# A change to a kernel

A Trainium2 kernel in Tile. Each change is traced through the code before it is run; then its result is given, and at the end why.

## The inputs

From the reference program:

~~~python
D_MODEL = 1024
BATCH = 1
SEQ = 1024
DEPTH = 1
GRID_W = 64
CTX_LEN = 256
ATT_HEADS = 16
ATT_KV_HEADS = 4
ATT_HEAD_DIM = 64
ATT_GROUP = ATT_HEADS // ATT_KV_HEADS
WINDOW = 128
ATT_BLOCK = 128
ROPE_BASE = 10000.0
ATT_SCALE = ATT_HEAD_DIM ** -0.5
ML_HEADS = 4
ML_QK_DIM = 128
ML_V_DIM = 256
ML_CHUNK = 128
D_FF = 2816
CONV_W = 3
EPS = 1e-6
NEG_INF = -1e30
ATT_Q_W = ATT_HEADS * ATT_HEAD_DIM
ATT_KV_W = ATT_KV_HEADS * ATT_HEAD_DIM
ML_QK_W = ML_HEADS * ML_QK_DIM
ML_V_W = ML_HEADS * ML_V_DIM
ML_GATE_W = 2 * 2 * ML_HEADS
IN_SPLITS = (ATT_Q_W, ATT_KV_W, ATT_KV_W, ML_QK_W, ML_QK_W, ML_V_W, ML_V_W, ML_GATE_W, D_MODEL, D_MODEL)
IN_W = ATT_Q_W + 2 * ATT_KV_W + 2 * ML_QK_W + 2 * ML_V_W + ML_GATE_W + 2 * D_MODEL
kernel_name = "hybrid_mlstm_swa_dit_layer"
_drawn_inputs = setup_inputs
def setup_inputs(seed: int = 0) -> dict:
    key = jax.random.key(seed)
    ks = jax.random.split(key, 24)
    f32 = jnp.float32
    def nrm(k, shape, scale):
        return jax.random.normal(k, shape, f32) * scale
    gate_offset = jnp.array([0.0, 3.0], f32).reshape(1, 1, 2, 1)
    return {
        "x": nrm(ks[0], (BATCH, SEQ, D_MODEL), 1.0),
        "c": nrm(ks[1], (BATCH, D_MODEL), 1.0),
        "ctx": nrm(ks[2], (BATCH, CTX_LEN, D_MODEL), 1.0),
        "c_ctx": nrm(ks[3], (D_MODEL,), 1.0),
        "w_mod": nrm(ks[4], (DEPTH, D_MODEL, 6 * D_MODEL), 0.5 * D_MODEL ** -0.5),
        "b_mod": nrm(ks[5], (DEPTH, 6 * D_MODEL), 0.02),
        "norm1_w": 1.0 + nrm(ks[6], (DEPTH, D_MODEL), 0.02),
        "w_in": nrm(ks[7], (DEPTH, D_MODEL, IN_W), D_MODEL ** -0.5),
        "q_norm_w": 1.0 + nrm(ks[8], (DEPTH, ATT_HEAD_DIM), 0.02),
        "k_norm_w": 1.0 + nrm(ks[9], (DEPTH, ATT_HEAD_DIM), 0.02),
        "attn_sink": nrm(ks[10], (DEPTH, ATT_HEADS), 0.5),
        "ml_gate_b": gate_offset + nrm(ks[11], (DEPTH, 2, 2, ML_HEADS), 0.3),
        "ml_norm_w": 1.0 + nrm(ks[12], (DEPTH, ML_V_W), 0.02),
        "w_branch_att": nrm(ks[13], (DEPTH, ATT_Q_W, D_MODEL), ATT_Q_W ** -0.5),
        "w_branch_ml": nrm(ks[14], (DEPTH, ML_V_W, D_MODEL), ML_V_W ** -0.5),
        "w_out": nrm(ks[15], (DEPTH, D_MODEL, D_MODEL), D_MODEL ** -0.5),
        "norm2_w": 1.0 + nrm(ks[16], (DEPTH, D_MODEL), 0.02),
        "w_up": nrm(ks[17], (DEPTH, D_MODEL, 2 * D_FF), D_MODEL ** -0.5),
        "conv_w": nrm(ks[18], (DEPTH, CONV_W, 2 * D_FF), CONV_W ** -0.5),
        "conv_b": nrm(ks[19], (DEPTH, 2 * D_FF), 0.02),
        "w_down": nrm(ks[20], (DEPTH, D_FF, D_MODEL), D_FF ** -0.5),
    }
def setup_inputs(seed=0):
    import zlib
    import numpy as np
    out = dict(_drawn_inputs(seed))
    spreads = {}
    factors = {'ctx': 4.151,
     'b_mod': 2.872,
     'norm1_w': 8.0,
     'q_norm_w': 8.0,
     'k_norm_w': 8.0,
     'attn_sink': 8.0,
     'ml_norm_w': 33.067,
     'norm2_w': 8.0,
     'conv_b': 8.0}
    for name, (base, spread) in spreads.items():
        noise = np.random.default_rng([zlib.crc32(name.encode()), seed]).standard_normal(out[name].shape)
        drawn = base * np.exp(spread * noise) if base else spread * noise
        out[name] = jnp.asarray(drawn.astype(out[name].dtype))
    for name, factor in factors.items():
        out[name] = (out[name] * factor).astype(out[name].dtype)
    return out
~~~

## The kernel

This version passes the check below. Parts that the changes do not touch are left out, as marked.

~~~python
import math
from contextlib import ExitStack, nullcontext
import concourse.bass as bass
import concourse.tile as tile
from concourse import mybir
from concourse._compat import with_exitstack
F32 = mybir.dt.float32
F32R = mybir.dt.float32r
AF = mybir.ActivationFunctionType
ALU = mybir.AluOpType
AX = mybir.AxisListType
PSUM = bass.MemoryType.PSUM
DRAM = bass.MemoryType.DRAM
P = 128
D = 1024
L = 1024
NCTX = 256
NT = NCTX + L
KT = D // P
NB = L // P
NCB = NCTX // P
NBLK = NT // P
HD = 64
# ... lines 24 to 33 left out
class Ctx:
    pass
def copy_act(nc, out, in_, scale=1.0):
    return nc.scalar.activation(out, in_, AF.Copy, scale=scale)
def split_from(nc, hi, lo, src, both=False):
# ... lines 39 to 41 left out
class Weights:
    def __init__(self, nc, tc, ctx, width, bufs, raw_bufs, name):
        self.nc = nc
        self.W = width
        self.name = name
        self.n = 0
        self.rp = ctx.enter_context(tc.tile_pool(name=f"{name}_raw", bufs=raw_bufs, reuse_waits="tile"))
        self.hp = ctx.enter_context(tc.tile_pool(name=f"{name}_h", bufs=bufs, reuse_waits="tile"))
        self.lp = ctx.enter_context(tc.tile_pool(name=f"{name}_l", bufs=bufs, reuse_waits="tile"))
    def pair(self, src, n, block=None):
# ... lines 52 to 59 left out
        h, lo = self.halves(i, n)
        self.last = split_from(nc, h, lo, raw)
        return h, lo
    def halves(self, i, n):
        h = self.hp.tile([P, 2, self.W], F32R, tag="h", name=f"{self.name}h{i}")[:, :, :n]
        lo = self.lp.tile([P, 2, self.W], F32R, tag="l", name=f"{self.name}l{i}")[:, :, :n]
        return h, lo
    def load(self, src, n, block=None):
        out = []
        for k2 in range(KT // 2):
            h, lo = self.pair(src[:, 2 * k2 : 2 * k2 + 2, :], n, block)
            for j in range(2):
                out.append((h[:, j], lo[:, j]))
        return out
def mm3(nc, ps, lhs, rhs, ls, rs, start=True, stop=True):
# ... lines 75 to 81 left out
def sl(a, n):
    return slice(a, a + n)
@with_exitstack
def layer_kernel(ctx: ExitStack, tc: tile.TileContext, A: dict, out: bass.AP, dbg=None):
    nc = tc.nc
    dbg = dbg or {}
    cp = ctx.enter_context(tc.tile_pool(name="cp", bufs=1, reuse_waits="tile"))
    dr = ctx.enter_context(tc.tile_pool(name="dr", bufs=1, space=DRAM, reuse_waits="tile"))
    ident = cp.tile([P, P], F32, name="ident")
    nc.sync.dma_start(ident, A["ident"])
# ... lines 92 to 98 left out
    V_C, V_N1, V_N2, V_BM, V_CB, V_CW = 0, 16, 24, 32, 80, 124
    mods = cp.tile([P, 4, KT], F32, name="mods")
    m2 = cp.tile([P, 3, KT], F32, name="m2")
    g_d = [dr.tile([1, D], F32, name=f"g{i}_d") for i in range(2)]
# ... lines 103 to 111 stand in the diff
    hL = [hp.tile([P, L], F32R, name=f"hL{k}") for k in range(KT)]
    hT = list(zip(hH, hL))
    gtile = hp.tile([P, NBLK, 16], F32, name="gtile")
    gb = hp.tile([P, 16], F32, name="gb")
    def mm_tile(name):
        return ps1.tile([P, 512], F32, tag="mm", name=name)
# ... lines 118 to 133 stand in the diff
        at = attention_setup(E, st)
        stage_startup(E, at)
        if "hT" in dbg:
            for k in range(KT):
# ... lines 138 to 143 stand in the diff
    if "sga" in dbg:
        dump(nc, tc, sga_d, dbg["sga"])
        dump(nc, tc, sgm_d, dbg["sgm"])
    if dbg.get("stop") in ("hT", "att"):
        ph1.close()
        psx.close()
        return
    with ExitStack() as st:
        stage_mlstm(E, st)
    if "mlT" in dbg:
        dump(nc, tc, mlT_d, dbg["mlT"])
    ph1.close()
    if dbg.get("stop") == "ml":
        psx.close()
        return
    with ExitStack() as st:
        stage_tail(E, st)
    psx.close()
def dump(nc, tc, src, dst):
    with tc.tile_pool(name="dump", bufs=2, reuse_waits="tile") as dp:
# ... lines 164 to 168 left out
    E.wmod = pool.tile([P, 512], F32, tag="wmod", name=f"wmb{n}", bufs=1)
    E.nc.sync.dma_start(E.wmod, E.A["w_modB"][n // KT][:, n % KT])
def mod_product(E, pool, n, last):
# ... lines 172 to 174 left out
        E.macc = pool.tile([P, 512], F32, tag="macc", name=f"macc{i}", bufs=1)
        E.maccs[i] = E.macc
# ... lines 177 to 183 left out
    if n + 1 < last:
        mod_load(E, pool, n + 1)
def mod_row(E, pool, i, bank=None, row=None):
    nc, q, o, acc = E.nc, i // 2, i % 2 * 4, E.maccs[i]
    ps = E.tp_tile(f"ms{i}") if bank is None else bank
    for j in range(4):
        nc.tensor.matmul(ps[:, j : j + 1], acc[:, j * P : (j + 1) * P], E.expo[:, 0:1], start=True, stop=True)
    b0 = 32 + (2 + q) * KT + o
    nc.vector.scalar_tensor_tensor(
        E.m2[:, q % 3, o : o + 4], ps[:, :4], -2.0, E.vecT[:, b0 : b0 + 4], op0=ALU.mult, op1=ALU.add
    )
    if i in (1, 7):
        pg = E.tp_tile(f"gT{q}") if bank is None else bank[:, P:]
        nc.tensor.transpose(pg[:KT, :P], E.m2[:, 0], E.ident)
        row = (pool.tile([P, 512], F32, tag="wmod", name=f"grow{q}", bufs=1) if row is None else row)[:KT, :P]
        nc.vector.tensor_copy(row, pg[:KT, :P])
        nc.sync.dma_start(E.g_d[q // 3].rearrange("o (k c) -> (o k) c", c=P), row)
def attention_setup(E, st):
# ... lines 202 to 209 stand in the diff
    TA = [ap.tile([P, NB, HD], F32, name=f"TA{i}") for i in range(2)]
    TB = [ap.tile([P, NB, HD], F32, name=f"TB{i}") for i in range(2)]
    def constants():
        nc.sync.dma_start(qw[:, 0], A["q_norm_w"].to_broadcast([P, HD]))
        nc.sync.dma_start(qw[:, 1], A["k_norm_w"].to_broadcast([P, HD]))
    def tables(cs):
# ... lines 216 to 223 stand in the diff
            w1 = qw[:, i, None, 0:32].to_broadcast([P, NB, 32])
            w2 = qw[:, i, None, 32:64].to_broadcast([P, NB, 32])
            nc.gpsimd.tensor_tensor(TA[i][:, :, 0:32], cosb, w1, op=ALU.mult)
            nc.gpsimd.tensor_tensor(TA[i][:, :, 32:64], cosb, w2, op=ALU.mult)
            nc.vector.scalar_tensor_tensor(TB[i][:, :, 0:32], sinb, -1.0, w2, op0=ALU.mult, op1=ALU.mult)
            nc.gpsimd.tensor_tensor(TB[i][:, :, 32:64], sinb, w1, op=ALU.mult)
# ... lines 230 to 236 stand in the diff
    mm_tile, tp_tile, s_tile, wts = E.mm_tile, E.tp_tile, E.s_tile, E.wts
    H = KT // 2
    with ExitStack() as st:
        sp = st.enter_context(tc.tile_pool(name="st1", bufs=1, reuse_waits="tile"))
        wp = st.enter_context(tc.tile_pool(name="stw", bufs=2, reuse_waits="tile"))
        xp = st.enter_context(tc.tile_pool(name="stx", bufs=11, reuse_waits="tile"))
        def block(name):
            return xp.tile([P, D], F32, tag="x", name=name)
        rows = sp.tile([P, 2, P], F32, name="vrows")
        nc.sync.dma_start(rows, A["vecs"].rearrange("(a p) c -> p a c", p=P))
        pv = tp_tile("pv")
        for a in range(2):
            nc.tensor.transpose(pv[:, a * P : (a + 1) * P], rows[:, a], ident)
# ... lines 250 to 254 left out
        ss = sp.tile([P, NBLK], F32, name="ss")
        rs = sp.tile([P, NBLK], F32, name="rs")
        def load(i):
            t = block(f"x{i}")
            src = A["ctx"][i * P : (i + 1) * P] if i < NCB else A["x"][(i - NCB) * P : (i - NCB + 1) * P]
            nc.sync.dma_start(t, src)
            return t
        def norm(i, t, late=None):
            junk = wp.tile([P, D], F32, tag="junk", name=f"xj{i}", bufs=1)
            with ExitStack() as pin:
                if late is not None:
                    pin.enter_context(tc.issue_after(late.ins))
                nc.scalar.activation(junk, t, AF.Square, accum_out=ss[:, i : i + 1])
            nc.gpsimd.tensor_scalar(ss[:, i : i + 1], ss[:, i : i + 1], 1.0 / D, EPS, op0=ALU.mult, op1=ALU.add)
            nc.gpsimd.tensor_tensor(rs[:, i : i + 1], ss[:, i : i + 1], expo[:, 0:1], op=ALU.pow)
            nc.vector.tensor_scalar(t, t, rs[:, i : i + 1], None, op0=ALU.mult)
        pm0 = s_tile("pm0")
        pm = [[pm0[0:2, 0:512], pm0[32:34, 512:1024]], [mm_tile("pm2")[0:2], mm_tile("pm3")[32:34]]]
        bT = vecT[:, 32:48].rearrange("p (s k) -> p s k", s=2)
        def modulation(i):
            mrow = sp.tile([P, 1024], F32, name=f"mrow{i}", tag="mrow")[:2]
            nc.vector.tensor_copy(mrow[:, 0:512], pm[i][0])
            copy_act(nc, mrow[:, 512:1024], pm[i][1])
            pT = tp_tile(f"pmT{i}")
            for j in range(8):
                nc.tensor.transpose(pT[:, 2 * j : 2 * j + 2], mrow[:, j * P : (j + 1) * P], ident[:2, :2])
# ... lines 281 to 293 left out
        def turn_context(k2):
            pt = tp_tile(f"xct{k2}")
# ... lines 296 to 340 left out
        def both(ps, w, n, ks):
# ... lines 342 to 345 left out
        def latent(t, k):
            pt = tp_tile(f"xt{t}_{k}")
            for c in range(4):
                nc.tensor.transpose(pt[:, c * P : (c + 1) * P], X[4 * t + c][:, k * P : (k + 1) * P], ident)
            hi, lo = E.hT[k]
# ... lines 351 to 373 left out
        def context_keys():
            for c in range(NCB):
# ... lines 376 to 384 left out
                with tc.issue_after(behind.ins):
                    nc.vector.tensor_tensor(
                        kv4, ps[:, :256].rearrange("p (h d) -> p h d", d=HD), rstd[:, :, None].to_broadcast([P, NKV, HD]), op=ALU.mult
                    )
                nc.vector.tensor_tensor(kv4, kv4, at.qw[:, 1, None, :].to_broadcast([P, NKV, HD]), op=ALU.mult)
                kk, kl = k_stack(kf, NKV, f"c{c}")
                for src, dst in ((kk, at.KcA), (kl, at.KcB)):
                    pt = tp_tile(f"kct{c}")
                    for h in range(NKV):
                        nc.tensor.transpose(pt[:, h * P : (h + 1) * P], src[:, h * P : (h + 1) * P], ident)
                    copy_act(nc, dst[:, :, c * P : (c + 1) * P], pt.rearrange("p (h t) -> p h t", h=NKV))
        cs = sp.tile([P, NB, HD], F32, name="cs")
        for i in range(4):
            if i % 2:
                ps2 = s_tile(f"cx{i}")
                pcx = [ps2[:, c * 512 : (c + 1) * 512] for c in range(NCB)]
            else:
                pcx = [mm_tile(f"cx{i}_{c}") for c in range(NCB)]
            w = []
            for k in range(0, KT, 2):
                h, lo = wts.pair(A["w_cx"][i][:, k : k + 2, :], 388, block)
                w += [(h[:, j], lo[:, j]) for j in range(2)]
                both(pcx, w + [None] * (KT - len(w)), 388, (k,))
# ... lines 408 to 411 left out
            if i == 2:
                at.tables(cs)
            if i == 0:
                context_keys()
            for c in range(NCB):
# ... lines 417 to 420 left out
                if mk > 0:
                    copy_act(nc, kvx[:, :mk], ps[:, :mk], scale=DQK ** -0.5)
                    nc.sync.dma_start(E.kx_d[c][:, a : a + mk], kvx[:, :mk])
                if mk < mv:
                    nc.vector.tensor_copy(kvx[:, mk:mv], ps[:, mk:mv])
                    nc.sync.dma_start(E.vx_d[c][:, a + mk - 512 : a + mv - 512], kvx[:, mk:mv])
                if mv < 388:
                    nc.vector.tensor_tensor(E.gtile[:, c], ps[:, mv:388], E.gb, op=ALU.add)
# ... lines 429 to 435 stand in the diff
    pp = st.enter_context(tc.tile_pool(name="atp", bufs=4, reuse_waits="tile"))
    fp = st.enter_context(tc.tile_pool(name="atf", bufs=2, reuse_waits="tile"))
    dp = st.enter_context(tc.tile_pool(name="atm", bufs=1, reuse_waits="tile"))
    G = {}
    S1, S2, S3, S4 = {}, {}, {}, {}
    def proj(g, b):
        if b == 0:
            G[g] = dict(
                w=wts.load(A["w_att0"] if g == 0 else A["w_att"][g - 1], 400 if g == 0 else 384),
                KA=kp.tile([P, L], F32R, tag="KA", name=f"KA{g}"),
                KB=kp.tile([P, L], F32R, tag="KB", name=f"KB{g}"),
                V=kp.tile([P, NB, P], F32R, tag="V", name=f"V{g}"),
            )
        n = f"{g}_{b}"
        ps = mm_tile(f"pq{n}")
        wn = 400 if g == 0 else 384
        mm3(nc, ps[:, :wn], hT, G[g]["w"], sl(b * P, P), sl(0, wn))
        if g == 0:
            nc.vector.tensor_tensor(E.gtile[:, NCB + b], ps[:, 384:400], E.gb, op=ALU.add)
        V = G[g]["V"]
        copy_act(nc, V[:, b, 0:HD], ps[:, 320:384])
        nc.vector.tensor_tensor(V[:, b, HD:P], ps[:, 320:384], V[:, b, 0:HD].bitcast(F32), op=ALU.subtract)
        sq = wp.tile([P, 320], F32, tag="sq", name=f"sq{n}", bufs=1)
        nc.scalar.activation(sq, ps[:, :320], AF.Square)
        ss = wp.tile([P, 8], F32, tag="ss", name=f"ss{n}", bufs=6)
        nc.vector.tensor_reduce(ss[:, :5], sq.rearrange("p (h d) -> p h d", d=HD), axis=AX.X, op=ALU.add)
        nc.gpsimd.tensor_scalar(ss[:, :5], ss[:, :5], 1.0 / HD, EPS, op0=ALU.mult, op1=ALU.add)
        nc.gpsimd.tensor_tensor(ss[:, :5], ss[:, :5], expo[:, :5], op=ALU.pow)
        nc.gpsimd.tensor_scalar(ss[:, :4], ss[:, :4], -(HD ** -0.5), 1.0, op0=ALU.mult, op1=ALU.mult)
        qf = wp.tile([P, 320], F32, tag="qf", name=f"qf{n}", bufs=2)
        t2 = wp.tile([P, 320], F32, tag="t2", name=f"t2{n}", bufs=2)
        for i, (o, nh) in enumerate(((0, 4), (256, 1))):
            w = nh * HD
            src = ps[:, o : o + w].rearrange("p (h d) -> p h d", d=HD)
            q3 = qf[:, o : o + w].rearrange("p (h d) -> p h d", d=HD)
            t3 = t2[:, o : o + w].rearrange("p (h d) -> p h d", d=HD)
            def tb(T, a, z):
                return T[:, b, None, a:z].to_broadcast([P, nh, z - a])
            nc.vector.tensor_tensor(q3, src, tb(TA[i], 0, 64), op=ALU.mult)
            nc.vector.tensor_tensor(t3[:, :, 0:32], src[:, :, 32:64], tb(TB[i], 0, 32), op=ALU.mult)
            nc.vector.tensor_tensor(t3[:, :, 32:64], src[:, :, 0:32], tb(TB[i], 32, 64), op=ALU.mult)
        nc.gpsimd.tensor_tensor(qf, qf, t2, op=ALU.add)
        S1[(g, b)] = (qf, ss)
    def stacks(g, b):
        n = f"{g}_{b}"
        qf, ss = S1.pop((g, b))
        kf = wp.tile([P, 2, HD], F32, tag="kf", name=f"kf{n}", bufs=2)
        nc.vector.tensor_scalar(kf, qf[:, None, 256:320].to_broadcast([P, 2, HD]), ss[:, 4:5], None, op0=ALU.mult)
        pt = tp_tile(f"qt{n}")
        for i in range(2):
# ... lines 486 to 502 stand in the diff
        n = f"{g}_{b}"
        QT, ss = S2.pop((g, b))
# ... lines 505 to 540 stand in the diff
        Ps, b0, b1 = S3.pop((g, b))
        nk = b1 - b0 + NCB
        po = mm_tile(f"po{n}")
        parts = []
        def values(kb, prior=None):
            ph, plo = parts[kb]
            v = G[g]["V"][:, b0 + kb] if kb < b1 - b0 else Vc[:, kb - (b1 - b0), g]
            with behind(prior):
                nc.tensor.matmul(po, v, ph, start=kb == 0, stop=False)
                nc.tensor.matmul(po, v, plo, start=False, stop=kb == nk - 1)
# ... lines 551 to 557 stand in the diff
            parts.append((ph, plo))
            if kb >= 2:
                values(kb - 2)
        values(nk - 2)
        values(nk - 1, FILL.products(6))
        o2 = wp.tile([HD, 512], F32, tag="o2", name=f"o2{n}", bufs=1)
        copy_act(nc, o2, po[HD:P])
        nc.vector.tensor_tensor(o2, po[0:HD], o2, op=ALU.add)
        nc.sync.dma_start(
            attT_d[g * 256 : (g + 1) * 256, b * P : (b + 1) * P].rearrange("(h d) t -> d h t", d=HD),
# ... lines 568 to 570 left out
    def behind(prior):
        return nullcontext() if prior is None else tc.issue_after(prior.ins)
    class Filler:
        def __init__(self):
            self.todo = []
        def products(self, n, prior=None):
            last = None
            while self.todo and n:
                with behind(prior):
                    last = self.todo.pop(0)()
                n -= 1
            return last
    FILL = Filler()
    FILL.tile = None
    def filler(n):
# ... lines 586 to 595 left out
        ps = E.fl_tile(f"g{c}_{t}")
        ts = sl(t * 512, 512)
# ... lines 598 to 600 left out
        FILL.todo = [one(i, w, x) for i, (w, x) in enumerate(todo)]
        FILL.tile = c, t, ps
    def filled():
        if not FILL.todo and FILL.tile is None:
            return
        FILL.products(len(FILL.todo))
        c, t, ps = FILL.tile
        FILL.tile = None
        o = fp.tile([P, 512], F32, tag="fo", name=f"fo{c}_{t}", bufs=1)
        copy_act(nc, o, ps)
# ... lines 611 to 613 left out
    seq = [(g, b) for g in range(NKV) for b in range(NB)]
# ... lines 615 to 631 left out
        filled()
        if done < 48:
            mod_product(E, dp, done, 48)
            done += 1
# ... lines 636 to 644 stand in the diff
    mlw = mp.tile([P, 2 * MLH], F32, name="mlw")
    nc.sync.dma_start(mlw, A["ml_norm_w"])
    mlmask = mp.tile([P, 2, P], F32, name="mlmask")
    nc.sync.dma_start(mlmask, A["mlmask"])
# ... lines 649 to 669 left out
    def load_kv(h):
        src, w = A["w_ml"][h], []
        for k2 in range(KT // 2):
            if h == 0 or k2 < KT // 2 - 1:
                hi, lo = wts.pair(src[:, 2 * k2 : 2 * k2 + 2, :], 384)
            else:
                hi, lo = wts.halves(f"kv{h}", 384)
                for j in range(2):
                    raw = bp.tile([P, 512], F32, tag="b512", name=f"wr{h}_{j}")[:, :384]
                    nc.sync.dma_start(raw, src[:, 2 * k2 + j, :])
                    E.wkv = split_from(nc, hi[:, j], lo[:, j], raw, both=True)
            w += [(hi[:, j], lo[:, j]) for j in range(2)]
# ... lines 682 to 703 left out
    def proj_q(h):
# ... lines 705 to 707 left out
        for t in range(2):
            ps = mm_tile(f"q{h}_{t}")
            mm3(nc, ps, w, hT, sl(0, DQK), sl(t * 512, 512))
            qh, ql = b512(f"qh{h}_{t}"), b512(f"ql{h}_{t}")
# ... lines 712 to 714 left out
    def trans_k(h):
        kT = []
        for t in range(2):
            pt = tp_tile(f"kT{h}_{t}")
# ... lines 719 to 734 left out
    def gate_math():
        with ExitStack() as s2:
            gp = s2.enter_context(tc.tile_pool(name="gt", bufs=1, reuse_waits="tile"))
# ... lines 738 to 772 left out
            def to_rows(src, name):
                pt = tp_tile(f"gT{name}")
# ... lines 775 to 811 left out
            pd = tp_tile("gdec")
# ... lines 813 to 825 left out
            for i, (nm, src) in enumerate((("g", g), ("wI", wI), ("wK", wK), ("em", em))):
                nc.tensor.transpose(pcs[:, i * P : (i + 1) * P], nat(src, f"gn{nm}"), ident)
# ... lines 828 to 830 left out
            GC.update(u_d=u_d, dec=dec, col=lambda nm, r: call[:, cols[nm] + r : cols[nm] + r + 1])
# ... lines 832 to 851 left out
    def decays(h, pin):
        with pin:
            for i in range(2):
                for d, _ in orders(h):
# ... lines 856 to 858 left out
                    for c in range(4):
                        nc.scalar.activation(u[:, c], u[:, c], AF.Exp, bias=GC["col"]("g", r0 + c))
    EARLY = 2
    def states(h):
        col, ks, VA = GC["col"], H[h]["k"], H[h]["V"]
        Cs = [None, None]
        CHL = [{}, {}]
        def update(d, i, c):
            r = rowidx(d, h, c)
            nm = f"{h}_{d}_{i}"
            kh = wp.tile([P, DQK], F32R, tag="kwh", name=f"kwh{nm}", bufs=3)
            kl = wp.tile([P, DQK], F32R, tag="kwl", name=f"kwl{nm}", bufs=3)
# ... lines 871 to 877 stand in the diff
                nc.vector.tensor_copy(Cs[d], pd[:, :DVA])
            else:
                nc.vector.scalar_tensor_tensor(
                    Cs[d], Cs[d], GC["dec"][:, r : r + 1], pd[:, :DVA], op0=ALU.mult, op1=ALU.add
                )
            if i >= NCB - 1:
                ch = wp.tile([P, DVA], F32R, tag=f"CH{d}", name=f"CH{nm}", bufs=3)
                cl = wp.tile([P, DVA], F32R, tag=f"CL{d}", name=f"CL{nm}", bufs=3)
                split_from(nc, ch, cl, Cs[d])
                CHL[d][i + 1] = (ch, cl)
        for i in range(EARLY):
            for d, order in orders(h):
                update(d, i, order[i])
        H[h].update(update=update, CHL=CHL)
    def core(h):
# ... lines 893 to 895 left out
        VA, CHL, update = hd["V"], hd["CHL"], hd["update"]
        SD = [[None, None], [None, None]]
        pS = []
        for t in range(2):
            pS.append(mm_tile(f"S{h}_{t}"))
            for c in range(4):
                mm3(nc, pS[t][:, c * P : (c + 1) * P], [kT[t]], [qT[t]], sl(c * P, P), sl(c * P, P))
        for t, d in [(i ^ d, d) for i in range(2) for d, _ in orders(h)]:
            Dm = DM.pop((h, t, d))
            nc.vector.tensor_tensor(Dm, pS[t].rearrange("p (c t) -> p c t", c=4)[:, :: (1, -1)[d]], Dm, op=ALU.mult)
            sh, slo = b512(f"sh{h}_{t}_{d}"), b512(f"sl{h}_{t}_{d}")
            split_from(nc, sh, slo, Dm.rearrange("p c t -> p (c t)"))
            SD[d][t] = (sh, slo)
        hf = rp.tile([P, NB, DV], F32, tag="hf", name=f"hf{h}", bufs=1)
        def output(d, i, c, first):
# ... lines 911 to 914 left out
            ps = tp_tile(f"o{nm}")
            mm3(nc, ps[:, :DVA], [SD[d][t]], [VA[c]], sl(o if d == 0 else 3 * P - o, P), sl(0, DVA))
            pi = (E.fl_tile if (i + d) % 2 else tp_tile)(f"i{nm}")
            mm3(nc, pi[:, :DVA], [qT[t]], [CHL[d].pop(i)], sl(o, P), sl(0, DVA))
            num = wp.tile([P, 260], F32, tag="num", name=f"nm{nm}", bufs=3)
            nc.scalar.activation(num[:, :257], pi[:, :257], AF.Copy, scale=col("wI", r))
# ... lines 921 to 941 left out
    def halves(h):
# ... lines 943 to 957 left out
    def turn(h):
        hf = H[h]["hf"]
        for t in halves(h):
            for v in range(2):
                pt = tp_tile(f"mt{h}_{t}_{v}")
# ... lines 963 to 967 left out
    E.sums_d = {n: dr.tile([P, 4, KT // 2, 512], F32, name=f"{n}_d") for n in ("s_ba", "t_at", "s_bm")}
# ... lines 969 to 971 left out
        two = [rp.tile([P, 4, DV], F32, tag="sg", name=f"{n}{i}_{j}", bufs=2) for j in range(2)]
# ... lines 973 to 994 left out
    bp = st.enter_context(tc.tile_pool(name="mlb", bufs=15, reuse_waits="tile"))
    wp = st.enter_context(tc.tile_pool(name="mlw", bufs=2, reuse_waits="tile"))
    rp = st.enter_context(tc.tile_pool(name="mlr", bufs=2, reuse_waits="tile"))
# ... lines 998 to 1021 left out
def stage_tail(E, st):
    nc, tc, A, ident, expo, vecT, dr, out, dbg = E.nc, E.tc, E.A, E.ident, E.expo, E.vecT, E.dr, E.out, E.dbg
    attT_d, mlT_d, sga_d, sgm_d = E.attT_d, E.mlT_d, E.sga_d, E.sgm_d
    mm_tile, tp_tile, s_tile = E.mm_tile, E.tp_tile, E.s_tile
    V_N2, V_BM, V_CB, V_CW = 24, 32, 80, 124
    tp1 = st.enter_context(tc.tile_pool(name="tl1", bufs=1, reuse_waits="tile"))
    sX, sA = ExitStack(), ExitStack()
    left = lambda name, bufs: sX.enter_context(tc.tile_pool(name=name, bufs=bufs, reuse_waits="tile"))
# ... lines 1030 to 1037 left out
    def load_raw(src, nm, ks=range(2)):
# ... lines 1039 to 1044 left out
    def load_w(src, nm, gate=None, ks=range(2), raws=None):
        out = []
        for k4 in ks:
            raw = (raws or load_raw(src, nm, [k4]))[k4]
            for k2 in range(2):
# ... lines 1050 to 1052 left out
                h, lo = op4(f"{nm}h{k4}_{k2}"), op4(f"{nm}l{k4}_{k2}")
# ... lines 1054 to 1060 left out
    mp = sM.enter_context(tc.tile_pool(name="tlm", bufs=1, reuse_waits="tile"))
    gp = sM.enter_context(tc.tile_pool(name="tlg", bufs=1, reuse_waits="tile"))
# ... lines 1063 to 1070 left out
    tiles = [(n, t, c) for n in range(2) for t in range(2) for c in range(4)]
# ... lines 1072 to 1086 left out
    def factors(src, wb, T, S):
        rows = lambda k, t: lambda k0: src[(k + k0) * P : (k + k0 + 2) * P, t].rearrange("(k p) t -> p k t", p=P)
        cols8 = lambda n, k: lambda k0: wb[n][:, k + k0 : k + k0 + 2]
        sums = lambda s, i: lambda k0: s[:, i, k0 : k0 + 2]
# ... lines 1091 to 1145 left out
        got, before = {}, y1
# ... lines 1147 to 1225 left out
    accp = sA.enter_context(tc.tile_pool(name="accp", bufs=8, side="right", reuse_waits="tile"))
# ... lines 1227 to 1232 left out
        ps = mm_tile(f"op{n}_{b}")
# ... lines 1234 to 1252 left out
    def scale(b, dst=None):
# ... lines 1254 to 1261 left out
    def affine(f, pt, k):
        nc.scalar.activation(f, pt, AF.Identity, bias=m2[:, 0, k : k + 1], scale=m2[:, 1, k : k + 1])
    def raw0(k):
        return acc[k // 2][:, (k % 2) * 512 : (k % 2 + 1) * 512]
    def first_half(k0):
        for k in range(k0, k0 + H):
            pt = tp_tile(f"x2t{k}")
            for c in range(4):
                nc.tensor.transpose(pt[:, c * P : (c + 1) * P], xs[c][k // 4][:, (k % 4) * P : (k % 4 + 1) * P], ident)
            affine(raw0(k), pt, k)
            put("b11" if k < H else "b21", k % H, raw0(k))
    RAW, t2r = [[], []], g1b.rearrange("p (k t) -> p k t", k=H)
    cols = slice(0, 256), slice(256, 512)
    sub = lambda o, a, b: nc.vector.tensor_tensor(o, a, b, op=ALU.subtract)
    def pair_sums(g, k, f):
        pt = tp_tile(f"x2p{g}_{k}")
        for i in range(2):
            for c in range(2):
                o = (2 * i + c) * P
                nc.tensor.transpose(pt[:, o : o + P], acc[4 + 2 * g + c][:, (k + i * H) * P : (k + i * H + 1) * P], ident)
        for i in range(2):
            affine(f[:, cols[i]], pt[:, cols[i]], k + i * H)
        RAW[g].append(f)
# ... lines 1285 to 1298 left out
    E.w_early = 3
    def weight_sums(k, a0, a1, b0, b1, eng=None):
        for w, i, o in ((a0, 0, k), (a1, 1, k), (b0, 0, NK + k), (b1, 1, NK + k)):
            (eng or nc.sync).dma_start(w, A["w_dn"][i, :, o])
        sub(a0, a1, a0)
        sub(a1, b1, a1)
        sub(b1, b1, a0)
# ... lines 1306 to 1312 stand in the diff
        lambda tag, n: accp.tile([P, L], F32, tag="a", name=n), B,
    )
    with tc.issue_after(SPLIT["m", 12].ins):
        w = load_w(A["w_o"][0], "wo0")
    raw = load_raw(A["w_o"][1], "wo1")
    for i, b in enumerate((4, 5, 6, 7, 0, 1, 2, 3)):
# ... lines 1319 to 1321 left out
        sq = square(b, 0)
        if 2 <= i < 2 + E.w_early:
            with tc.issue_after(sq.ins):
                weight_sums(i - 2, *[x512(f"w{x}{i - 2}", F32, 5 + i % 2) for x in range(4)], eng=nc.scalar)
# ... lines 1326 to 1334 stand in the diff
    xs = [(x512(f"xna{b}", F32, 4), x512(f"xnb{b}", F32, 4)) for b in range(4)]
    for b in range(4):
        for n in range(2):
            nc.vector.tensor_scalar(xs[b][n], acc[b][:, n * 512 : (n + 1) * 512], RS[b][:, 3:4], None, op0=ALU.mult)
# ... lines 1339 to 1343 left out
    scale(4)
    U.lead(0)
    U.prep_apart(0, lambda n, dt=F32R: x512(n, dt, 1))
    scale(5)
# ... lines 1348 to 1353 left out
    scale(6)
# ... lines 1355 to 1361 left out
    scale(7)
# ... lines 1363 to 1380 left out
    E.__dict__.update(xm_d=xm_d, g2b=g2b, T=T, weight_sums=weight_sums, sA=sA, sX=sX, x512=x512, rawp=rawp, op4=op4, op2=op2, accp=accp, U=U)
    stage_ffn(E, st)
def product(nc, ps, lhs, rhs, start, stop=True):
# ... lines 1384 to 1386 left out
        nc.tensor.matmul(ps, lh, rh, start=start and i == 0, stop=False, skip_group_check=True)
        nc.tensor.matmul(ps, lh, rl, start=False, stop=False, skip_group_check=True)
        nc.tensor.matmul(ps, ll, rh, start=False, stop=stop and i == n - 1, skip_group_check=True)
class Units:
    def __init__(self, nc, src, raw, op4, op2, bank, out, B):
        self.nc, self.src, self.raw, self.op4, self.op2, self.bank, self.out, self.B = nc, src, raw, op4, op2, bank, out, B
# ... lines 1393 to 1453 left out
    def prep2_apart(self, j):
        h, lo = [self.v(self.op4(f"q2{x}{j}")) for x in "hl"]
# ... lines 1456 to 1481 left out
def stage_ffn(E, st):
    nc, tc, A, vecT, dr, out = E.nc, E.tc, E.A, E.vecT, E.dr, E.out
# ... lines 1484 to 1517 left out
    def rows(src, k0, cs):
# ... lines 1519 to 1580 left out
    dx = st.enter_context(tc.tile_pool(name="ffx", bufs=4, side="right", reuse_waits="tile"))
# ... lines 1582 to 1624 left out
    banks = {}
    ix = 0
    for p in range(7):
        ps = banks[p] = banks[p - 2] if p in (2, 5, 6) else (yb if p % 2 else xb)(p)
# ... lines 1629 to 1676 left out
def host_arrays(inp):
# ... lines 1678 to 1683 left out
    a["ctx"] = f["ctx"][0]
    a["ident"] = np.eye(P, dtype=np.float32)
    a["vecs"] = np.concatenate(
# ... lines 1687 to 1692 left out
    a["w_modA"] = np.stack([pk(np.concatenate([wm[:, i * 512 : i * 512 + 512], wm[:, 1024 + i * 512 : 1536 + i * 512]], axis=1)) for i in range(2)])
    a["w_modB"] = np.stack([pk(wm[:, 2048 + q * 512 : 2560 + q * 512]) for q in range(8)])
# ... lines 1695 to 1699 left out
    cat = lambda *w: pk(np.concatenate(w, axis=1))
    qkv = [(aq[:, g * 256 : (g + 1) * 256], ak[:, g * 64 : (g + 1) * 64], av[:, g * 64 : (g + 1) * 64]) for g in range(4)]
    a["w_att0"] = cat(*qkv[0], mg)
    a["w_att"] = np.stack([cat(*qkv[g]) for g in range(1, 4)])
    cx = np.concatenate([mk, mv, mg], axis=1)
    a["w_cx"] = np.stack([pk(cx[:, i * 388 : (i + 1) * 388]) for i in range(4)])
    kv = [(mk[:, h * 128 : (h + 1) * 128], mv[:, h * 256 : (h + 1) * 256]) for h in range(4)]
    a["w_ml"] = np.stack([cat(*kv[h]) for h in range(4)])
    a["w_mlqo"] = np.stack([cat(mq[:, h * 128 : (h + 1) * 128], mo[:, h * 256 : (h + 1) * 256]) for h in range(4)])
    a["w_g"] = np.stack([pk(w[:, c * P : (c + 1) * P]) for w in (ga, gm) for c in range(8)])
    def halves(w):
        return np.stack([pk(w[:, :512]), pk(w[:, 512:])])
    a["w_ba"], a["w_bm"], a["w_o"] = halves(f["w_branch_att"][0]), halves(f["w_branch_ml"][0]), halves(f["w_out"][0])
    wu = f["w_up"][0]
    a["w_up"] = np.stack(
        [cat(wu[:, u * P : (u + 1) * P], wu[:, DFF + u * P : DFF + (u + 1) * P]) for u in range(NFC)]
    )
    a["w_dn"] = halves(f["w_down"][0])
    a["q_norm_w"], a["k_norm_w"], a["sink"] = f["q_norm_w"], f["k_norm_w"], f["attn_sink"]
    a["gate_b"] = f["ml_gate_b"].reshape(1, 16)
    a["ml_norm_w"] = f["ml_norm_w"].reshape(8, P).T
    t = np.arange(L)
    inv = (np.float32(10000.0) ** (-np.arange(16, dtype=np.float32) / np.float32(16))).astype(np.float32)
    row, colp = (t // 64).astype(np.float32), (t % 64).astype(np.float32)
    ang = np.concatenate([row[:, None] * inv, colp[:, None] * inv], axis=1).astype(np.float32)
    a["rope"] = np.concatenate([np.cos(ang), np.sin(ang)], axis=1).astype(np.float32)
    i = np.arange(P)
# ... lines 1727 to 1734 stand in the diff
    return {k: np.ascontiguousarray(v) for k, v in a.items()}
def kernel(**inputs):
    import numpy as np
    import concourse.bacc as bacc
# ... lines 1739 to 1741 left out
    A = {
# ... lines 1743 to 1750 left out
~~~

## The check

Each version is built for the chip and then run in the instruction-level simulator with its race detector on. The run must end, and the outputs must be finite and agree with the reference within bounds. A version can fail by a data race, a semaphore race, a deadlock, NaN or inf, wrong values, a read of memory that it has not written, or a refusal by the build. The simulator fills memory that was never written with NaN and refuses most reads of bytes that still belong to an earlier tile. Tile gives a tile its slot at its first write; tiles of one tag take their slots in the order in which the code first writes them, while other ready work may be reordered; a deadlock over slots is found when the kernel is built.

## Change 1, to the kernel above

~~~diff
--- before.py
+++ after.py
@@ -103,9 +103,18 @@
     sil = cp.tile([P, KT, 2], F32, name="sil")
     psx = ExitStack()
     ps1 = psx.enter_context(tc.tile_pool(name="ps_mm", bufs=2, space=PSUM, reuse_waits="tile"))
-    pst = psx.enter_context(tc.tile_pool(name="ps_tp", bufs=3, space=PSUM, reuse_waits="tile"))
+    pst = psx.enter_context(tc.tile_pool(name="ps_tp", bufs=1, space=PSUM, reuse_waits="tile"))
     psx_s = ExitStack()
-    pss = psx_s.enter_context(tc.tile_pool(name="ps_s", bufs=1, space=PSUM, reuse_waits="tile"))
+    psx.callback(psx_s.close)
+    PS = Ctx()
+    def banks(tag, n, bufs, third):
+        psx_s.close()
+        pool = psx_s.enter_context(tc.tile_pool(name=f"ps_{tag}", bufs=bufs, space=PSUM, reuse_waits="tile"))
+        setattr(PS, tag, lambda name: pool.tile([P, n], F32, tag=tag, name=name))
+        PS.third, PS.turn = None, 0
+        if third:
+            PS.third = psx_s.enter_context(tc.tile_pool(name=f"ps_{tag}t", bufs=2, space=PSUM, reuse_waits="tile"))
+    banks("s", 1024, 1, True)
     ph1 = ExitStack()
     hp = ph1.enter_context(tc.tile_pool(name="hTp", bufs=1, reuse_waits="tile"))
     hH = [hp.tile([P, L], F32R, name=f"hH{k}") for k in range(KT)]
@@ -118,16 +127,19 @@
     def fl_tile(name):
         return ps1.tile([P, 512], F32, tag="fl", name=name, bufs=1)
     def tp_tile(name):
+        PS.turn += 1
+        if PS.third is not None and PS.turn % 3:
+            return PS.third.tile([P, 512], F32, tag="tq", name=name)
         return pst.tile([P, 512], F32, tag="tp", name=name)
     def s_tile(name):
-        return pss.tile([P, 1024], F32, tag="s", name=name)
+        return PS.s(name)
     kx_d = dr.tile([NCB, P, MLH * DQK], F32, name="kx_d")
     vx_d = dr.tile([NCB, P, MLH * DV], F32, name="vx_d")
     E = Ctx()
     E.__dict__.update(
         nc=nc, tc=tc, A=A, ident=ident, expo=expo, vecT=vecT, mods=mods, m2=m2, g_d=g_d, maccs={}, hT=hT, gtile=gtile, gb=gb, dr=dr, out=out,
         attT_d=attT_d, mlT_d=mlT_d, sga_d=sga_d, sgm_d=sgm_d, kx_d=kx_d, vx_d=vx_d, sil3=sil, sil=sil[:, :, 0], dbg=dbg,
-        mm_tile=mm_tile, fl_tile=fl_tile, tp_tile=tp_tile, s_tile=s_tile, psx_s=psx_s,
+        mm_tile=mm_tile, fl_tile=fl_tile, tp_tile=tp_tile, s_tile=s_tile, banks=banks, PS=PS,
     )
     E.wts = Weights(nc, tc, ph1, 400, 5, 2, "w1")
     with ExitStack() as st:
@@ -138,6 +150,7 @@
                 nc.sync.dma_start(dbg["hT"][0, k * P : (k + 1) * P], hH[k].bitcast(F32))
                 nc.sync.dma_start(dbg["hT"][1, k * P : (k + 1) * P], hL[k].bitcast(F32))
         if dbg.get("stop") != "hT":
+            banks("s", 2048, 1, False)
             stage_attention(E, st, at)
     if "attT" in dbg:
         dump(nc, tc, attT_d, dbg["attT"])
@@ -202,8 +215,7 @@
     nc, tc, A = E.nc, E.tc, E.A
     ap = st.enter_context(tc.tile_pool(name="at1", bufs=1, reuse_waits="tile"))
     at = Ctx()
-    maskA = ap.tile([P, 640], F32, name="maskA")
-    mask7 = ap.tile([P, 512], F32, name="mask7")
+    mask = ap.tile([P, 7 * P], F32, name="mask")
     nsink = ap.tile([P, 16], F32, name="nsink")
     sink = ap.tile([P, 16], F32, name="sink")
     qw = ap.tile([P, 2, HD], F32, name="qw")
@@ -216,8 +228,7 @@
         nc.sync.dma_start(cs, A["rope"].rearrange("(b p) c -> p b c", p=P))
         nc.sync.dma_start(sink, A["sink"].to_broadcast([P, 16]))
         nc.sync.dma_start(E.gb, A["gate_b"].to_broadcast([P, 16]))
-        nc.sync.dma_start(maskA, A["maskA"])
-        nc.sync.dma_start(mask7, A["mask7"])
+        nc.sync.dma_start(mask, A["mask"])
         nc.gpsimd.tensor_scalar(nsink, sink, -1.0, 1.0, op0=ALU.mult, op1=ALU.mult)
         cosb, sinb = cs[:, :, 0:32], cs[:, :, 32:64]
         for i in range(2):
@@ -230,7 +241,7 @@
     KcA = ap.tile([P, NKV, NCTX], F32R, name="KcA")
     KcB = ap.tile([P, NKV, NCTX], F32R, name="KcB")
     Vc = ap.tile([P, NCB, NKV, P], F32R, name="Vc")
-    at.__dict__.update(maskA=maskA, mask7=mask7, nsink=nsink, sink=sink, qw=qw, TA=TA, TB=TB, KcA=KcA, KcB=KcB, Vc=Vc, constants=constants, tables=tables)
+    at.__dict__.update(mask=mask, nsink=nsink, sink=sink, qw=qw, TA=TA, TB=TB, KcA=KcA, KcB=KcB, Vc=Vc, constants=constants, tables=tables)
     return at
 def stage_startup(E, at):
     nc, tc, A, ident, expo, vecT, mods = E.nc, E.tc, E.A, E.ident, E.expo, E.vecT, E.mods
@@ -429,7 +440,7 @@
 def stage_attention(E, st, at):
     nc, tc, A, ident, expo, hT, wts, vecT = E.nc, E.tc, E.A, E.ident, E.expo, E.hT, E.wts, E.vecT
     mm_tile, tp_tile, s_tile, attT_d = E.mm_tile, E.tp_tile, E.s_tile, E.attT_d
-    maskA, mask7, nsink, sink, TA, TB = at.maskA, at.mask7, at.nsink, at.sink, at.TA, at.TB
+    mask, nsink, sink, TA, TB = at.mask, at.nsink, at.sink, at.TA, at.TB
     KcA, KcB, Vc = at.KcA, at.KcB, at.Vc
     kp = st.enter_context(tc.tile_pool(name="atk", bufs=2, reuse_waits="tile"))
     wp = st.enter_context(tc.tile_pool(name="atw", bufs=2, reuse_waits="tile"))
@@ -486,17 +497,10 @@
             nc.tensor.transpose(pt[:, i * P : (i + 1) * P], qf[:, i * P : (i + 1) * P], ident)
         nc.tensor.transpose(pt[:, 256:384], kf.rearrange("p r d -> p (r d)"), ident)
         QT = wp.tile([P, 512], F32R, tag="QT", name=f"QT{n}", bufs=3)
-        Q4 = QT.rearrange("p (i r t) -> p r i t", i=2, r=2)
-        pq = pt[:, 0:256].rearrange("p (i t) -> p i t", i=2)
-        halves = slice(0, HD), slice(HD, P)
-        for r in range(2):
-            hi, lo = halves[r], halves[1 - r]
-            copy_act(nc, Q4[hi, r], pq[hi])
+        copy_act(nc, QT[:, 0:256], pt[:, 0:256])
         ts = sl(b * P, P)
         copy_act(nc, G[g]["KA"][:, ts], pt[:, 256:384])
-        for r in range(2):
-            hi, lo = halves[r], halves[1 - r]
-            nc.vector.tensor_tensor(Q4[lo, r], pq[hi], Q4[hi, r].bitcast(F32), op=ALU.subtract)
+        nc.vector.tensor_tensor(QT[:, 256:512], pt[:, 0:256], QT[:, 0:256].bitcast(F32), op=ALU.subtract)
         nc.vector.tensor_tensor(G[g]["KB"][:, ts], pt[:, 256:384], G[g]["KA"][:, ts].bitcast(F32), op=ALU.subtract)
         S2[(g, b)] = (QT, ss)
     def scores(g, b):
@@ -505,36 +509,54 @@
         b0, b1 = max(b - 1, 0), min(b + 2, NB)
         nl = (b1 - b0) * P
         W = nl + NCTX
-        off = 512 - nl
-        mask = maskA[:, 128:640] if b == 0 else (mask7 if b == NB - 1 else maskA)
+        lat = sl(b0 * P, nl)
         KA, KB = G[g]["KA"], G[g]["KB"]
+        if b == 0:
+            places = ((0, nl, 384), (1024, 1024 + nl, 384))
+        elif b == NB - 1:
+            places = ((NCTX, 0, 0), (1024 + NCTX, 1024, 0))
+        else:
+            places = ((512 - nl, 512, 256), (1536 - nl, 1536, 256))
         st4 = wp.tile([P, 16], F32, tag="st", name=f"st{n}", bufs=4)
         Ps, prior = [], None
-        for h in range(4):
-            ps = s_tile(f"s{n}_{h}")
-            q = QT[:, h * P : (h + 1) * P]
+        for i in range(2):
+            ps = s_tile(f"s{n}_{i}")
+            work = []
+            for r, (al, ac, _) in enumerate(places):
+                rows = sl(r * HD, HD)
+                qh, ql = QT[rows, sl(i * P, P)], QT[rows, sl(256 + i * P, P)]
+                both = []
+                for at_, w, (ka, kb) in (
+                    (al, nl, (KA[rows, lat], KB[rows, lat])),
+                    (ac, NCTX, (KcA[rows, g], KcB[rows, g])),
+                ):
+                    both.append([(ps[:, at_ : at_ + w], q, k) for q, k in ((qh, ka), (ql, ka), (qh, kb))])
+                work.append(both[0] + both[1])
             with behind(prior):
-                nc.tensor.matmul(ps[:, off:512], q, KA[:, b0 * P : b1 * P], start=True, stop=False)
-                nc.tensor.matmul(ps[:, off:512], q, KB[:, b0 * P : b1 * P], start=False, stop=True)
-                nc.tensor.matmul(ps[:, 512 : 512 + NCTX], q, KcA[:, g], start=True, stop=False)
-                last = nc.tensor.matmul(ps[:, 512 : 512 + NCTX], q, KcB[:, g], start=False, stop=True)
-            prior = FILL.products(6) if h in (0, 1, 2) else None
-            pm = pp.tile([P, 640], F32, tag="P", name=f"P{n}_{h}", bufs=8)
-            hh = 4 * g + h
-            nc.vector.tensor_tensor_reduce(
-                pm[:, :W], ps[:, off : off + W], mask[:, :W], scale=ss[:, h : h + 1], scalar=nsink[:, hh : hh + 1],
-                op0=ALU.add, op1=ALU.min, accum_out=st4[:, h : h + 1],
-            )
-            nc.scalar.activation(
-                pm[:, :W], pm[:, :W], AF.Exp, bias=st4[:, h : h + 1], scale=-1.0, accum_out=st4[:, 4 + h : 5 + h]
-            )
-            Ps.append(pm)
+                for j in range(6):
+                    for r in range(2):
+                        o, q, k = work[r][j]
+                        nc.tensor.matmul(o, q, k, start=j % 3 == 0, stop=j % 3 == 2)
+            prior = FILL.products(12) if i == 0 else None
+            for r, (al, ac, m) in enumerate(places):
+                h = 2 * i + r
+                a = min(al, ac)
+                pm = pp.tile([P, 640], F32, tag="P", name=f"P{n}_{h}", bufs=8)
+                hh = 4 * g + h
+                nc.vector.tensor_tensor_reduce(
+                    pm[:, :W], ps[:, a : a + W], mask[:, m : m + W], scale=ss[:, h : h + 1], scalar=nsink[:, hh : hh + 1],
+                    op0=ALU.add, op1=ALU.min, accum_out=st4[:, h : h + 1],
+                )
+                nc.scalar.activation(
+                    pm[:, :W], pm[:, :W], AF.Exp, bias=st4[:, h : h + 1], scale=-1.0, accum_out=st4[:, 4 + h : 5 + h]
+                )
+                Ps.append((pm, 0 if al < ac else NCTX, 0 if ac < al else nl))
         nc.vector.tensor_tensor(st4[:, 8:12], st4[:, 0:4], sink[:, 4 * g : 4 * g + 4], op=ALU.add)
         nc.scalar.activation(st4[:, 8:12], st4[:, 8:12], AF.Exp)
         nc.vector.tensor_tensor(st4[:, 8:12], st4[:, 8:12], st4[:, 4:8], op=ALU.add)
         nc.vector.reciprocal(st4[:, 12:16], st4[:, 8:12])
         for h in range(4):
-            nc.gpsimd.tensor_scalar(Ps[h][:, :W], Ps[h][:, :W], st4[:, 12 + h : 13 + h], 1.0, op0=ALU.mult, op1=ALU.mult)
+            nc.gpsimd.tensor_scalar(Ps[h][0][:, :W], Ps[h][0][:, :W], st4[:, 12 + h : 13 + h], 1.0, op0=ALU.mult, op1=ALU.mult)
         S3[(g, b)] = (Ps, b0, b1)
     def pv(g, b):
         n = f"{g}_{b}"
@@ -551,7 +573,9 @@
         for kb in range(nk):
             pt = tp_tile(f"pt{n}_{kb}")
             for h in range(4):
-                turned = nc.tensor.transpose(pt[:, h * P : (h + 1) * P], Ps[h][:, kb * P : (kb + 1) * P], ident)
+                p, lat, ctx = Ps[h]
+                at_ = lat + kb * P if kb < b1 - b0 else ctx + (kb - (b1 - b0)) * P
+                nc.tensor.transpose(pt[:, h * P : (h + 1) * P], p[:, at_ : at_ + P], ident)
             ph = pp.tile([P, 512], F32R, tag="ph", name=f"ph{n}_{kb}", bufs=3)
             plo = pp.tile([P, 512], F32R, tag="pl", name=f"pl{n}_{kb}", bufs=3)
             split_from(nc, ph, plo, pt)
@@ -636,9 +660,8 @@
 def stage_mlstm(E, st):
     nc, tc, A, ident, expo, hT, wts, dr = E.nc, E.tc, E.A, E.ident, E.expo, E.hT, E.wts, E.dr
     mm_tile, tp_tile, s_tile, mlT_d, gtile = E.mm_tile, E.tp_tile, E.s_tile, E.mlT_d, E.gtile
-    E.psx_s.close()
-    psd = E.psx_s.enter_context(tc.tile_pool(name="ps_d", bufs=2, space=PSUM, reuse_waits="tile"))
-    E.d_tile = lambda name: psd.tile([P, 512], F32, tag="d", name=name)
+    E.banks("d", 512, 2, True)
+    E.d_tile = E.PS.d
     mp = st.enter_context(tc.tile_pool(name="ml1", bufs=1, reuse_waits="tile"))
     kp = st.enter_context(tc.tile_pool(name="mlk", bufs=13, reuse_waits="tile"))
     vp = st.enter_context(tc.tile_pool(name="mlv", bufs=13, reuse_waits="tile"))
@@ -871,7 +894,7 @@
             wk = col("wK", r)
             E.kw = nc.gpsimd.tensor_scalar(kh, ks[c], wk, 1.0, op0=ALU.mult, op1=ALU.mult)
             nc.vector.scalar_tensor_tensor(kl, ks[c], wk, kh.bitcast(F32), op0=ALU.mult, op1=ALU.subtract)
-            pd = psd.tile([P, 512], F32, tag="d", name=f"dC{nm}")
+            pd = E.d_tile(f"dC{nm}")
             mm3(nc, pd[:, :DVA], [(kh, kl)], [VA[c]], sl(0, P), sl(0, DVA))
             if i == 0:
                 Cs[d] = wp.tile([P, DVA], F32, tag=f"C{d}", name=f"C{nm}", bufs=1)
@@ -1306,7 +1329,6 @@
         sub(b0, b0, b1)
         for i, o in enumerate((a0, b1, a1, b0)):
             nc.sync.dma_start(T[:, i, k], o)
-    psc = E.psx_s
     U = Units(
         nc, lambda j: A["w_up"][j], lambda n: rawp.tile([P, KT, 256], F32, tag="raw", name=n), op4, op2,
         lambda tag, n: dict(A=mm_tile, F=E.fl_tile, B=tp_tile, C=lambda n: E.c_tile(n))[tag](n),
@@ -1326,9 +1348,8 @@
     norm_factors()
     with tc.issue_after(held.ins):
         w = load_w(A["w_o"][1], "wo1", g1b[:, 512:1024], raws=raw)
-    E.psx_s.close()
-    psc = st.enter_context(tc.tile_pool(name="ps_c", bufs=2, space=PSUM, reuse_waits="tile"))
-    E.c_tile = lambda n: psc.tile([P, 512], F32, tag="C", name=n)
+    E.banks("c", 512, 2, True)
+    E.c_tile = E.PS.c
     for b in range(4):
         project(1, b, w)
         square(b)
@@ -1727,8 +1748,7 @@
     prev = np.where(i[None, :] >= i[:, None], 0.0, NEG)
     nxt = np.where(i[None, :] <= i[:, None], 0.0, NEG)
     z = np.zeros((P, P))
-    a["maskA"] = np.concatenate([prev, z, nxt, z, z], axis=1).astype(np.float32)
-    a["mask7"] = np.concatenate([prev, z, z, z], axis=1).astype(np.float32)
+    a["mask"] = np.concatenate([z, z, prev, z, nxt, z, z], axis=1).astype(np.float32)
     fw = np.where(i[:, None] <= i[None, :], 0.0, NEG)
     bw = np.where(i[:, None] >= i[None, :], 0.0, NEG)
     a["mlmask"] = np.stack([fw, bw], axis=1).astype(np.float32)
~~~

### Trace

1. The diff, hunk by hunk.
- `ps_tp` goes from 3 slots to 1. New `banks(tag, n, bufs, third)` closes `psx_s`, opens `ps_{tag}` and optionally a 2-slot pool of tag `tq`.
- `tp_tile` rotates over `tq`, `tq`, `tp` when `PS.third` exists, otherwise always `tp`.
- Before attention: `banks("s", 2048, 1, False)`, a 4-bank score tile.
- `maskA`, `mask7` become one `mask` [P, 896]; load, `at` fields and names follow.
- `stacks`: `QT[:, 0:256]` holds hi, `QT[:, 256:512]` lo, on the partitions of `pt`.
- `scores`: two heads per `ps`, K=64 matmuls from partitions 0 and 64, three products each; `places` gives columns and mask offsets.
- `pv`: transposes index by `(lat, ctx)`.
- mLSTM and tail open their pools through `banks("d"...)` and `banks("c"...)`; `psc` is removed.
- Host builds `mask = [z, z, prev, z, nxt, z, z]`.

2. Does PSUM fit? The Trainium skill, page "PSUM — Partial Sum Buffer", gives 8 banks of 512 fp32. Fixed: `mm` 2, `fl` 1, `tp` 1 = 4. Startup: `s` 2 + `tq` 2 = 8. Attention: `s` 4 = 8. mLSTM: `d` 2 + `tq` 2 = 8. Tail: `c` 2 + `tq` 2 = 8. The old total was 2+1+3+2 = 8 as well. SBUF shrinks: 896 mask columns replace 1152. Pools still close in stack order, since `psx.callback(psx_s.close)` is registered after `pst` and so runs first.

3. Does one `tp` slot deadlock in attention? `stacks`: `pt` is written by three transposes and read by two copies and two subtractions, whose outputs `QT`, `KA`, `KB` are other tags. `pv`: `pt{n}_{kb}` is read by `split_from(nc, ph, plo, pt)`. Trips kb = 0, 1, 2 fill the 3 slots of `ph`. At kb = 3, `ph3` needs the slot of `ph0`, freed by `values(0)`, written at kb = 2. So every release comes from an instruction earlier in program order. `mod_row` with `bank=None`: `ps` is read by the `scalar_tensor_tensor` before `pg` is written, so one slot is enough. The driving loop (lines 615 to 631) is left out.

4. Does the rotation starve elsewhere? Calls go tq, tq, tp. In `output`, `ps` and `pi` are consecutive calls: (tq, tq) uses both slots, and (tq, tp) or (tp, tq) uses one of each. The slots number three in all, as many as in the old 3-slot pool. In the tail the `d` arrangement stays open until `E.banks("c", 512, 2, True)`. A `tq` tile taken before that line and used after it would belong to a closed pool. The printed `tp_tile` uses in the tail (`first_half`, `pair_sums`) read `pt` within the same trip; the bodies of `Units`, `scale` and `norm_factors` are left out. `s_tile` in mLSTM or the tail would now reach a closed pool too. The old code closed `psx_s` at the start of `stage_mlstm`, and no call is printed there. `E.d_tile = E.PS.d` and `E.c_tile = E.PS.c` are set by `setattr` one line earlier.

5. Bank layout of `ps` (banks 0 to 3 = columns 0, 512, 1024, 1536).
- b = 0: nl = 256, W = 512. r = 0: latent 0:256, context 256:512, bank 0. r = 1: 1024:1280 and 1280:1536, bank 2.
- b = 3: nl = 384, W = 640. r = 0: latent 128:512 (bank 0), context 512:768 (bank 1). r = 1: 1152:1536 (bank 2), 1536:1792 (bank 3).
- b = 7: b0 = 6, b1 = 8, nl = 256. r = 0: context 0:256, latent 256:512. r = 1: 1024:1280 and 1280:1536.
No output crosses a bank. The reduce reads `ps[:, a : a + W]`: 0:512, 1024:1536, 128:768, 1152:1792, exactly the written columns.

6. Do the two row tiles collide? `rows = sl(r * HD, HD)` puts both operands at partition 0 or 64, a legal row position, with the output on all 128 partitions. The same PSUM page warns that different row tiles must not write one bank at the same time. By step 5, r = 0 touches only banks 0 and 1 and r = 1 only banks 2 and 3, in all three cases. Across i, the next `s` tile takes the single slot after both reduces have read the old one, and those wait on the matmuls. The banks are disjoint, though they lie in one tile.

7. Written-bits at b = 0 and b = 7, where two groups share a bank. For one r the order is j = 0 (start), 1, 2 (stop) on latent, then j = 3 (start), 4, 5 on context. The start at j = 3 clears bits over the bank, not data, and the latent group is already complete; matmuls finish in program order per the Trainium skill, page "TensorE: Matmul & The Clock Gate". The interleaved r = 1 starts clear bank 2, never bank 0. Sums survive.

8. Is the product right? Transpose i of `qf[:, i*P:(i+1)*P]` puts head 2i on partitions 0:64 and head 2i+1 on 64:128. So `QT[rows, sl(i*P, P)]` is hi of head `h = 2*i + r`, and column 256 + i*128 is its lo. `kf` is k broadcast twice, so `KA` is k-hi and `KB` k-lo on both halves. The sum is qh·ka + ql·ka + qh·kb, lacking only lo·lo, like `product`. For context, `k_stack` is left out. The old stacked q was [hi; lo] for r = 0 and [lo; hi] for r = 1 against the same `KcA`, which requires k-hi on both halves. Could `KcB` be [kl; 0]? Then r = 1 would have lost its hi·lo term in the old code, so the printed use points to k-lo on both halves. The scales `ss[:, h]` and `nsink[:, hh]` use the same h.

9. The new subtraction reads `pt[:, 0:256]` from PSUM and `QT[:, 0:256]` from SBUF, one PSUM input, all from partition 0. `copy_act` writes that hi half first.

10. Mask offsets; blocks 0 to 6 are z, z, prev, z, nxt, z, z.
- m = 384, W = 512: z, nxt, z, z = own, next, context. Matches old `maskA[:, 128:640]`.
- m = 256, W = 640: prev, z, nxt, z, z, ending at 896.
- m = 0, W = 512: z, z, prev, z = context, block 6, block 7.
All agree with step 5.

11. `pv` indices. b = 0: (lat 0, ctx 256); kb 0..3 read 0, 128, 256, 384. b = 3: (0, 384); kb 3, 4 read 384, 512, ending at 640. b = 7: al > ac gives (256, 0); kb 0, 1 read 256, 384 and kb 2, 3 read 0, 128, matching `V[:, b0 + kb]` then `Vc`. The local names `p, lat, ctx` are not used by `values`. The removed `turned` has no printed reader. Filler products fall from 18 to 12 per call, and `filled()` drains the rest with `FILL.products(len(FILL.todo))`.

12. Weighing. No certain fault appears in the printed lines. The riskiest new access is the pair of row-tile matmuls into one `s` tile, closed by the 1024 offset in `places`; a tile-level objection remains possible. Next come a slot cycle on the single `tp` slot and a tile held across a `banks` call, both in omitted lines. The forecast is a pass.

Verdict before the run: it passes the check (chance of passing: 70 in 100).

### Result

The version passed the check. It also gave the right result on a Trainium2 chip.

## Why change 1 passed

A near version failed with a data race:

~~~text
PsumBankConflict: PSUM bank conflict (core 0): PE WRITE(s0_1_0_1606) and the earlier PE WRITE(s0_1_0_1606) both use PSUM bank 6, partitions 0-31, and nothing orders them: the earlier instruction is PE instruction #691 and engine PE is only synchronized with PE instructions through #650. PSUM collision: two Tensor Engine matmuls from different row tiles (stationary operands at SBUF partitions 0 and 64, tiling mode 64x128) write the same PSUM bank quadrant (partitions 0-127 and 0-127) without ordering. The PE array runs different row tiles of one tiling mode concurrently; on trn2 this is NRT error 1004 (PSUM_COLLISION) at 4 or more fp32 columns per matmul and silently wrong sums at 1-2 columns [cut]
~~~

From that version to this one:

~~~diff
--- before.py
+++ after.py
@@ -104,5 +104,5 @@
     psx = ExitStack()
     ps1 = psx.enter_context(tc.tile_pool(name="ps_mm", bufs=2, space=PSUM, reuse_waits="tile"))
-    pst = psx.enter_context(tc.tile_pool(name="ps_tp", bufs=2, space=PSUM, reuse_waits="tile"))
+    pst = psx.enter_context(tc.tile_pool(name="ps_tp", bufs=1, space=PSUM, reuse_waits="tile"))
     psx_s = ExitStack()
     psx.callback(psx_s.close)
@@ -114,5 +114,5 @@
         PS.third, PS.turn = None, 0
         if third:
-            PS.third = psx_s.enter_context(tc.tile_pool(name=f"ps_{tag}t", bufs=1, space=PSUM, reuse_waits="tile"))
+            PS.third = psx_s.enter_context(tc.tile_pool(name=f"ps_{tag}t", bufs=2, space=PSUM, reuse_waits="tile"))
     banks("s", 1024, 1, True)
     ph1 = ExitStack()
@@ -129,5 +129,5 @@
     def tp_tile(name):
         PS.turn += 1
-        if PS.third is not None and PS.turn % 3 == 0:
+        if PS.third is not None and PS.turn % 3:
             return PS.third.tile([P, 512], F32, tag="tq", name=name)
         return pst.tile([P, 512], F32, tag="tp", name=name)
@@ -151,5 +151,5 @@
                 nc.sync.dma_start(dbg["hT"][1, k * P : (k + 1) * P], hL[k].bitcast(F32))
         if dbg.get("stop") != "hT":
-            banks("s", 1536, 1, False)
+            banks("s", 2048, 1, False)
             stage_attention(E, st, at)
     if "attT" in dbg:
@@ -517,5 +517,5 @@
             places = ((NCTX, 0, 0), (1024 + NCTX, 1024, 0))
         else:
-            places = ((512 - nl, 512, 256), (1024, 1024 - NCTX, 0))
+            places = ((512 - nl, 512, 256), (1536 - nl, 1536, 256))
         st4 = wp.tile([P, 16], F32, tag="st", name=f"st{n}", bufs=4)
         Ps, prior = [], None
@@ -532,6 +532,4 @@
                 ):
                     both.append([(ps[:, at_ : at_ + w], q, k) for q, k in ((qh, ka), (ql, ka), (qh, kb))])
-                if r == 0 and nl == 384:
-                    both.reverse()
                 work.append(both[0] + both[1])
             with behind(prior):
~~~

The weak place is the pair of score matmuls interleaved by `for r in range(2)`, with operands at `rows = sl(r * HD, HD)`, partitions 0 and 64. The deciding rule comes from the Trainium skill, page "PSUM — Partial Sum Buffer", and the message agrees: different row tiles must not write one bank at the same time, even on disjoint columns.

`(1536 - nl, 1536, 256)` keeps it right, with room from `banks("s", 2048, 1, False)`, paid for by cutting `ps_tp` to `bufs=1`. For a middle block nl = 384. r = 0 writes 128:512 and 512:768, the tile's banks 0 and 1. r = 1 writes 1152:1536 and 1536:1792, banks 2 and 3.

The near version had 1536 columns and `(1024, 1024 - NCTX, 0)`. Its r = 1 context scores went to 768:1024, sharing bank 1 with r = 0's 512:768. `both.reverse()` moved r = 0's context group to j = 0..2 and left r = 1's at j = 3..5. That separates them in issue order only, and the message says "nothing orders them". The tile `s0_1_0_1606` is g = 0, b = 1, i = 0, the first middle block. The pair is likely those two context groups, with bank 6 the tile's middle bank. The near version on a chip: not run.

The trace in hindsight. Steps 5 and 6 decided it: they placed r = 0 in banks 0 and 1 and r = 1 in banks 2 and 3 for b = 0, 3 and 7, the separation the near version lacked in the middle blocks. One remark in step 4 is too broad: in `output`, `pi` comes from `fl_tile` when `(i + d) % 2` is 1, so `ps` and `pi` are consecutive `tp_tile` calls only in the other trips; nothing turned on it. Steps 3 and 4 rested on left-out lines (the driving loop, `Units`, `scale`, `norm_factors`), and step 8 inferred the layout of `KcB` without `k_stack`. The pass settles the doubts of step 12 for the check: no objection to two row tiles in one `s` tile, no slot cycle on the single `tp` slot, no failure from a tile held across `banks`. The correct values bear out step 8.

To carry over. When a change splits matmuls into row tiles (operands at partitions 0 and 64) writing one PSUM tile, divide every output column range by 512 in each branch of the layout and check that no bank is shared between row tiles. Spacing the writes apart in issue order does not order them.
